# A change to a kernel

A Trainium2 kernel in Tile. Each change is traced through the code before it is run; then its result is given, and at the end why.

## The inputs

From the reference program:

~~~python
D_MODEL = 1024
BATCH = 1
SEQ = 256
DEPTH = 2
CTX_LEN = 256
GRID_W = 64
N_Q_HEADS = 8
N_KV_HEADS = 2
HEAD_DIM = 64
ATTN_WIDTH = N_Q_HEADS * HEAD_DIM
KV_WIDTH = N_KV_HEADS * HEAD_DIM
Q_BLOCK = 128
ROPE_THETA = 10000.0
LRU_WIDTH = 512
LRU_BLOCKS = 8
LRU_BLOCK = LRU_WIDTH // LRU_BLOCKS
CONV_WIDTH = 4
LRU_C = 8.0
N_DIRS = 2
MIX_WIDTH = ATTN_WIDTH + LRU_WIDTH
IN_WIDTH = ATTN_WIDTH + 2 * KV_WIDTH + 2 * LRU_WIDTH
N_EXPERTS = 16
N_EXPERT_GROUPS = 4
EXPERTS_PER_GROUP = N_EXPERTS // N_EXPERT_GROUPS
TOP_K = 2
D_EXPERT = 512
N_MOD = 6
NORM_EPS = 1e-6
kernel_name = "hybrid_gqa_rglru_grouped_moe_dit"
_drawn_inputs = setup_inputs
def setup_inputs(seed: int = 0) -> dict:
    key = jax.random.key(seed)
    ks = jax.random.split(key, 32)
    f32 = jnp.float32
    D = D_MODEL
    def nrm(k, shape, scale):
        return jax.random.normal(k, shape, f32) * scale
    a_pow = jax.random.uniform(ks[16], (DEPTH, N_DIRS, LRU_WIDTH), f32, minval=0.9, maxval=0.999)
    a_base = a_pow ** (1.0 / LRU_C)
    lru_lambda = jnp.log(a_base) - jnp.log1p(-a_base)
    return {
        "x": nrm(ks[0], (BATCH, SEQ, D), 1.0),
        "c": nrm(ks[1], (BATCH, D), 1.0),
        "ctx": nrm(ks[2], (BATCH, CTX_LEN, D), 1.0),
        "c_ctx": nrm(ks[3], (D,), 1.0),
        "ada_w": nrm(ks[4], (DEPTH, D, N_MOD * D), 0.5 * D ** -0.5),
        "ada_b": nrm(ks[5], (DEPTH, N_MOD * D), 0.02),
        "norm1_g": 1.0 + nrm(ks[6], (DEPTH, D), 0.02),
        "w_in": nrm(ks[7], (DEPTH, D, IN_WIDTH), D ** -0.5),
        "q_norm_g": 1.0 + nrm(ks[8], (DEPTH, HEAD_DIM), 0.02),
        "k_norm_g": 1.0 + nrm(ks[9], (DEPTH, HEAD_DIM), 0.02),
        "conv_w": nrm(ks[10], (DEPTH, CONV_WIDTH, LRU_WIDTH), CONV_WIDTH ** -0.5),
        "conv_b": nrm(ks[11], (DEPTH, LRU_WIDTH), 0.02),
        "lru_wa": nrm(ks[12], (DEPTH, N_DIRS, LRU_BLOCKS, LRU_BLOCK, LRU_BLOCK), LRU_BLOCK ** -0.5),
        "lru_ba": nrm(ks[13], (DEPTH, N_DIRS, LRU_WIDTH), 0.1),
        "lru_wx": nrm(ks[14], (DEPTH, N_DIRS, LRU_BLOCKS, LRU_BLOCK, LRU_BLOCK), LRU_BLOCK ** -0.5),
        "lru_bx": nrm(ks[15], (DEPTH, N_DIRS, LRU_WIDTH), 0.1),
        "lru_lambda": lru_lambda,
        "attn_out_g": 1.0 + nrm(ks[17], (DEPTH, ATTN_WIDTH), 0.02),
        "lru_out_g": 1.0 + nrm(ks[18], (DEPTH, LRU_WIDTH), 0.02),
        "w_out": nrm(ks[19], (DEPTH, MIX_WIDTH, D), MIX_WIDTH ** -0.5),
        "norm2_g": 1.0 + nrm(ks[20], (DEPTH, D), 0.02),
        "router_w": nrm(ks[21], (D, N_EXPERTS), D ** -0.5),
        "router_b": nrm(ks[22], (N_EXPERTS,), 0.01),
        "exp_w_gate": nrm(ks[23], (DEPTH, N_EXPERTS, D, D_EXPERT), D ** -0.5),
        "exp_w_up": nrm(ks[24], (DEPTH, N_EXPERTS, D, D_EXPERT), D ** -0.5),
        "exp_w_down": nrm(ks[25], (DEPTH, N_EXPERTS, D_EXPERT, D), D_EXPERT ** -0.5),
        "final_g": 1.0 + nrm(ks[26], (D,), 0.02),
    }
def setup_inputs(seed=0):
    import zlib
    import numpy as np
    out = dict(_drawn_inputs(seed))
    spreads = {}
    factors = {'q_norm_g': 4.987,
     'k_norm_g': 3.853,
     'lru_ba': 8.0,
     'attn_out_g': 2.997,
     'lru_out_g': 4.079,
     'final_g': 2.777}
    for name, (base, spread) in spreads.items():
        noise = np.random.default_rng([zlib.crc32(name.encode()), seed]).standard_normal(out[name].shape)
        drawn = base * np.exp(spread * noise) if base else spread * noise
        out[name] = __import__('jax').numpy.asarray(drawn.astype(out[name].dtype))
    for name, factor in factors.items():
        out[name] = (out[name] * factor).astype(out[name].dtype)
    return out
~~~

## The kernel

This version passes the check below. Parts that the changes do not touch are left out, as marked.

~~~python
import contextlib
from contextlib import ExitStack
import numpy as np
import concourse.bacc as bacc
import concourse.bass as bass
import concourse.tile as tile
from concourse import bass_utils, mybir
from concourse._compat import with_exitstack
from concourse.masks import make_identity
F32 = mybir.dt.float32
BF16 = mybir.dt.bfloat16
I32 = mybir.dt.int32
AF = mybir.ActivationFunctionType
OP = mybir.AluOpType
AX = mybir.AxisListType
P = 128
D = 1024
KC = D // P
S = 256
T = 512
DEPTH = 2
NE = 16
# ... lines 23 to 28 stand in the diff
VOFF = {}
_o = 0
for _l in range(DEPTH):
    for _n, _w in _VL:
        VOFF[_n, _l] = _o
        _o += _w
VC = _o
_o += 16
VRW = _o
_o += KC * NE
VRB = _o
_o += NE
NV = _o
# ... lines 42 to 48 stand in the diff
def _consts():
    c = {}
    i = np.arange(P)
    c["tri"] = (i[:, None] < i[None, :]).astype(np.float32)
    rot = np.zeros((P, P))
    for m in range(P):
        if (m % 32) < 16:
            rot[m + 16, m] = -1.0
        else:
            rot[m - 16, m] = 1.0
    c["rot"] = rot
    c["blk"] = (i[:, None] // 64 == i[None, :] // 64)
    hsel = np.zeros((P, 32))
    hsel[:64, 0] = 1
    hsel[64:, 1] = 1
    c["hsel"] = hsel
    arsel = np.zeros((P, 64))
    arsel[:, 0] = 1
# ... lines 67 to 77 stand in the diff
    inv = (np.float32(10000.0) ** (-np.arange(0, 32, 2, dtype=np.float32) / np.float32(32))).astype(np.float32)
    cc = np.arange(P) % 64
    ang = np.where((cc // 32 == 0)[:, None], r[None, :] * inv[cc % 16][:, None], col[None, :] * inv[cc % 16][:, None])
    ang = ang.astype(np.float32)
    c["cos"] = np.cos(ang)
    c["sin"] = np.sin(ang)
    out = np.zeros((P, NCST), np.float32)
    for n, (o, w) in COFF.items():
        out[:, o:o + w] = np.asarray(c[n], np.float32)
    return out
@with_exitstack
def backbone(ctx: ExitStack, tc: tile.TileContext, a: dict):
    nc = tc.nc
    pe, act, dve, pool = nc.tensor, nc.scalar, nc.vector, nc.gpsimd
    def mm(out, lhsT, rhs, start, stop):
        pe.matmul(out, lhsT, rhs, start=start, stop=stop)
    const = ctx.enter_context(tc.tile_pool(name="const", bufs=1))
    wpool = ctx.enter_context(tc.tile_pool(name="wpool", bufs=4))
    dram = ctx.enter_context(tc.tile_pool(name="dram", bufs=1, space=bass.MemoryType.DRAM))
    pp = {}
    def psum_pool(stack, name, **bufs):
        pp["pool"] = stack.enter_context(tc.tile_pool(name=name, bufs=1, space=bass.MemoryType.PSUM, reuse_waits="tile"))
        pp["bufs"] = bufs
    def psb(name, tag, n=512):
        t = pp["pool"].tile([P, 512], F32, name=name, tag=tag, bufs=pp["bufs"][tag])
        return t[:, 0:n]
    def ps_mm(name, n=512):
        return psb(name, "mm", n)
    def ps_tr(name):
        return psb(name, "tr")
# ... lines 108 to 110 left out
    ident_t = const.tile([P, P], F32, name="ident")
    make_identity(nc, ident_t[:])
    ident = ident_t[:]
    nc.sync.dma_start(vec[:], a["vec"])
    for t in range(4):
        src = a["ctx"] if t < 2 else a["x"]
        nc.sync.dma_start(xtok[:, t, :], src[0, (t % 2) * P:(t % 2 + 1) * P, :])
    def C(n):
        o, w = COFF[n]
        return cst[:, o:o + w]
# ... lines 121 to 131 left out
    def load_ada(l, g):
        src = a["ada_w"][l].rearrange("(p k) n -> p k n", k=KC)
        out = []
        for h in range(4):
            t = wchunk(f"ada{l}_{g}_{h}").rearrange("p (k n) -> p k n", k=2)
            nc.sync.dma_start(t, src[:, 2 * h:2 * h + 2, g * 2048:(g + 1) * 2048])
            out.append(t)
        ada_w[l, g] = out
    def load_win(l, lo, n):
        src = a["w_in"][l].rearrange("(k p) n -> p k n", p=P)
        t = wchunk(f"win{l}_{lo}")[:, 0:KC * n].rearrange("p (k n) -> p k n", k=KC)
        nc.sync.dma_start(t, src[:, :, lo:lo + n])
        return t
    def load_wout(l, h):
        t = wchunk(f"wout{l}_{h}").rearrange("p (k n) -> p k n", k=KC)
# ... lines 147 to 151 left out
    def load_expert(l, e):
        g = wchunk(f"wg{l}_{e}").rearrange("p (k n) -> p k n", k=8)
        u = wchunk(f"wu{l}_{e}").rearrange("p (k n) -> p k n", k=8)
        d = wchunk(f"wd{l}_{e}").rearrange("p (k n) -> p k n", k=4)
        nc.sync.dma_start(g, a["exp_w_gate"][l, e].rearrange("(p k) n -> p k n", k=8))
        nc.sync.dma_start(u, a["exp_w_up"][l, e].rearrange("(p k) n -> p k n", k=8))
        nc.sync.dma_start(d, a["exp_w_down"][l, e].rearrange("(p k) n -> p k n", k=4))
        return g, u, d
    load_ada(0, 0)
# ... lines 161 to 163 left out
    act.activation(csil[:, :, 0:2], vec[:, VC:VC + 16].rearrange("p (k r) -> p k r", r=2), AF.Silu)
    rw = const.tile([P, KC, 32], F32, name="rw")
    pool.memset(rw[:], 0.0)
    pool.tensor_copy(rw[:, :, 0:NE], vec[:, VRW:VRW + KC * NE].rearrange("p (k e) -> p k e", e=NE))
# ... lines 168 to 170 left out
    pool.tensor_copy(tri[:], C("tri"))
    vals = const.tile([P, 4, NE, 6], BF16, name="vals")
    for t in range(4):
        pool.tensor_copy(vals[:, t, :, 0], C("slot")[:, 0:1].broadcast_to([P, NE]))
        pool.tensor_copy(vals[:, t, :, 1], C("slot")[:, 1 + t:2 + t].broadcast_to([P, NE]))
    sp8 = const.tile([P, 16], F32, name="sp8")
    nsp8 = const.tile([P, 16], F32, name="nsp8")
    with tc.tile_pool(name="spt", bufs=1) as sp:
        x = sp.tile([P, 16], F32, name="sx")
# ... lines 180 to 183 left out
        t = sp.tile([P, 16], F32, name="st")
# ... lines 185 to 210 left out
    rows = {}
    def ada_mm(l, g, tmp, keep=None):
        ws = ada_w.pop((l, g))
        ps = psb("pada", "ada")
        for k in range(KC):
            w = ws[k // 2]
            for j in range(4):
                mm(ps[32 * j:32 * j + 32, :], csil[:, k, :], w[:, k % 2, j * 512:(j + 1) * 512], k == 0, k == KC - 1)
        sb = (keep or tmp).tile([P, 512], F32, name=f"adas{l}{g}", tag=f"adas{g}" if keep else "adas", bufs=1)
        if g == 0:
            dve.tensor_copy(sb[:], ps)
            pt = ps_tr("padt")
            for i in range(4):
                pe.transpose(pt[:, i * P:(i + 1) * P], sb[:, i * P:(i + 1) * P], ident)
            v = pt.rearrange("p (i j r) -> p j i r", j=4, r=32)
            b = V("ada_b", l, 0, 16).rearrange("p (j i) -> p j i", j=4)
            for r in range(2):
                o = mod[l][:, r, :].rearrange("p (j i) -> p j i", j=4)
                dve.tensor_tensor(o, v[:, :, :, r], b, op=OP.add)
                dve.scalar_tensor_tensor(A1[l][:, r, :], mod[l][:, r, 8:16], 1.0, V("n1", l, 0, 8), op0=OP.add, op1=OP.mult)
            return
        b = tmp.tile([P, 512], F32, name="adab", tag="adab", bufs=1)
        pool.memset(b[:], 0.0)
        for r in range(2):
            nc.gpsimd.dma_start(b[r::32, :], a["ada_b"][l, g * 2048:(g + 1) * 2048].rearrange("(j n) -> j n", j=4))
        dve.tensor_tensor(sb[:], ps, b[:], op=OP.add)
        if g == 2:
            for r in range(2):
                nc.gpsimd.dma_start(b[r:r + 64:32, :], a["norm2_g"][l].rearrange("(j n) -> j n", j=2))
            dve.scalar_tensor_tensor(sb[0:64, :], sb[0:64, :], 1.0, b[0:64, :], op0=OP.add, op1=OP.mult)
        rows[l, g, 0] = sb
        if l == 0:
            pw = ps_tr("pswap")
            mm(pw, C("swap"), sb[:], True, True)
            sw = (keep or tmp).tile([P, 512], F32, name=f"adax{l}{g}", tag=f"adax{g}" if keep else "adax", bufs=1)
            act.copy(sw[:], pw)
            rows[l, g, 1] = sw
    def bcast(l, i, t, rs):
        for q, r in enumerate(rs):
            for h in range(2):
                j = 2 * (i % 2) + h
                pool.partition_broadcast(t[:, q, h * 512:(h + 1) * 512], rows[l, 1 + i // 2, r][32 * j:32 * j + 1, :])
    def rsqrt_small(y, m, t):
        dve.tensor_scalar(y.bitcast(I32), m.bitcast(I32), 1, None, op0=OP.logical_shift_right)
        dve.tensor_scalar(y.bitcast(I32), y.bitcast(I32), -1, 0x5F3759DF, op0=OP.mult, op1=OP.add)
        for _ in range(3):
# ... lines 257 to 269 left out
        t = tmp.tile([P, 512], F32, name="nt", tag="t2", bufs=5)
# ... lines 271 to 303 left out
    def mixer(l, hp, R):
        last = l == DEPTH - 1
# ... lines 306 to 309 left out
        st = ExitStack()
        tmp = st.enter_context(tc.tile_pool(name=f"mx{l}", bufs=1))
# ... lines 312 to 332 left out
        ps = proj(wkv, 0)
        act.copy(kT[:], ps)
        vt = tmp.tile([P, 4, P], F32, name="vt", bufs=1)
        pv = ps_mm("pv")
# ... lines 337 to 344 left out
            dve.tensor_tensor(t1[:], ps, C("sin"), op=OP.mult)
            dve.tensor_tensor(x, x, C("cos"), op=OP.mult)
# ... lines 347 to 349 left out
        ps = ps_mm("pks")
# ... lines 351 to 377 left out
        for grp in range(2):
            r_, i_, th_ = {}, {}, {}
            for c in (2 * grp, 2 * grp + 1):
                for d in range(2):
                    for g in range(2):
                        ps = ps_tr("pgate")
                        mm(ps, bd[:, (d * 2 + g) * 4 + c, :], uc[:, c, :], True, True)
# ... lines 385 to 387 left out
            for (c, d), r in r_.items():
                o = 8 * l + 4 * d + c
                th = lp.tile([P, T], F32, name="th", tag="gate", bufs=12)
                act.activation(th[:], r[:], AF.Tanh, scale=sp8[:, o:o + 1])
                th_[c, d] = th
                dve.tensor_tensor(i_[c, d][:], i_[c, d][:], uc[:, c, :], op=OP.mult)
            for (c, d), r in r_.items():
                o = 8 * l + 4 * d + c
                act.activation(r[:], r[:], AF.Exp, scale=nsp8[:, o:o + 1])
# ... lines 397 to 417 left out
        act.copy(qs[:, 0:nq], pqs[:, 0:nq])
        pt = ps_tr("pqt")
        nt = nq // P
        for t in range(nt):
            pe.transpose(pt[:, t * P:(t + 1) * P], qs[:, t * P:(t + 1) * P], ident)
        qss = tmp.tile([P, nt, 4, 2], F32, name="qss", bufs=1)
        dve.tensor_copy(qss[:], pt[:, 0:nq].rearrange("p (t j r) -> p t j r", j=4, r=32)[:, :, :, 0:2])
        qr = rstd_tok(qss[:], 64, tmp, [P, nt, 4, 2], "q")
        dve.tensor_scalar(qr[:], qr[:], 0.125, None, op0=OP.mult)
        bc = st.enter_context(tc.tile_pool(name=f"bc{l}", bufs=1))
        rs = (0,) if last else (0, 1)
        g1b = bc.tile([P, len(rs), D], F32, name="g1b")
        a2b = bc.tile([P, len(rs), D], F32, name="a2b")
        b2b = bc.tile([P, len(rs), D], F32, name="b2b")
        def scores(s, j, qt):
# ... lines 433 to 435 left out
            sc = [psb("psc", "sc", nk) for h in range(2)]
            for h in range(2):
                b = slice(64 * h, 64 * h + 64)
                mm(sc[h], qT[b, j, o:o + P], kT[b, 0:nk], True, True)
            out = []
            for h in range(2):
                mx = tmp.tile([P, 1], F32, name="mx", tag="mx", bufs=6)
                dve.tensor_reduce(mx[:], sc[h], axis=AX.X, op=OP.max)
# ... lines 444 to 446 left out
                act.activation(Pm[:, 0:nk], sc[h], AF.Exp, bias=mx[:], scale=qr[:, ti, j, h:h + 1], accum_out=sm[:])
                out.append((Pm, sm))
            return out
        def probs(s, j, qt, pm, PT):
            nk = T if s else S
            for h in range(2):
# ... lines 453 to 455 left out
                pt = ps_tr("ppt")
                for kc in range(nk // P):
                    pe.transpose(pt[:, kc * P:(kc + 1) * P], Pm[:, kc * P:(kc + 1) * P], ident)
                act.copy(PT[h][:, 0:nk // P, :], pt[:, 0:nk].rearrange("p (c q) -> p c q", q=P))
        def values(s, j, qt, PT):
            nkc = (T if s else S) // P
            pav = ps_mm("pav", P)
            for kc in range(nkc):
                for h in range(2):
                    b = slice(64 * h, 64 * h + 64)
                    mm(pav[b, :], vt[:, kc, b], PT[h][:, kc, :], kc == 0, kc == nkc - 1)
            act.copy(qT[:, j, s * S + qt * P:s * S + (qt + 1) * P], pav)
        def gb_chunk(c):
            ps = proj(wgb, c * P, q0)
            g = t2("gel")
            act.activation(g[:, 0:nq], ps, AF.Gelu_apprx_tanh)
            x = rec[:, c, q0:]
            dve.tensor_tensor(x, x, g[:, 0:nq], op=OP.mult)
        def stat(c, src, g, i):
            x = src[:, c, q0:]
            sq = t2("sqr")
# ... lines 477 to 482 stand in the diff
            cur = nxt
            if i + 1 < len(units):
                nxt = scores(*units[i + 1])
# ... lines 486 to 502 stand in the diff
        for t in range(nt):
            pe.transpose(pt[:, t * P:(t + 1) * P], ars[:, t * P:(t + 1) * P], ident)
        ass = tmp.tile([P, nt, 2], F32, name="ass", bufs=1)
        dve.tensor_reduce(ass[:], pt[:, 0:nq].rearrange("p (t j r) -> p t r j", j=4, r=32)[:, :, 0:2, :], axis=AX.X, op=OP.add)
        ar = rstd_tok(ass[:], 512, tmp, [P, nt, 2], "ar")
        ada_mm(l, 2, tmp, R)
        bcast(l, 2, a2b, rs)
        n = nq
        h2d[l] = dram.tile([2 * n, 512], F32, name=f"h2d{l}")
        yd[l] = dram.tile([4 * n, 512], F32, name=f"yd{l}")
        h2v = h2d[l][:].rearrange("(t p h) c -> t p (h c)", p=P, h=2)
        ss2 = tmp.tile([P, 4, 2], F32, name="ss2", bufs=1)
        plg = psb("plog", "sc")
        for t in range(nt):
            tt = t0 + t
            ri = 0 if tt >= 2 else 1
            for h in range(2):
                cs = slice(h * 512, (h + 1) * 512)
                pa, pr = ps_mm("pwa"), psb("pwr", "sc")
                x = xtok[:, tt, cs]
                for c in range(4):
                    mm(pa, qT[:, c, tt * P:(tt + 1) * P], wo[h][:, c, :], c == 0, c == 3)
                for c in range(4):
                    mm(pr, rec[:, c, tt * P:(tt + 1) * P], wo[h][:, 4 + c, :], c == 0, c == 3)
                y = t2("yw")
                dve.scalar_tensor_tensor(y[:], pa, ar[:, t, 0:1], g1b[:, ri, cs], op0=OP.mult, op1=OP.mult)
                dve.tensor_tensor(x, x, y[:], op=OP.add)
                y = t2("yw")
                dve.scalar_tensor_tensor(y[:], pr, ar[:, t, 1:2], g1b[:, ri, cs], op0=OP.mult, op1=OP.mult)
# ... lines 532 to 541 left out
            dve.scalar_tensor_tensor(hv, xa[:].rearrange("t (p k) -> t p k", k=KC), r[:, 0:1],
                                     b2b[:, ri, :].rearrange("t (p k) -> t p k", k=KC), op0=OP.mult, op1=OP.add)
            nc.gpsimd.dma_start(h2v[t], h2[:].rearrange("t k p -> t (k p)"))
            for h in range(2):
                pt = ps_tr("ph2")
                for k in range(4):
                    pe.transpose(pt[:, k * P:(k + 1) * P], h2[:, 4 * h + k, :], ident)
                hc = t2("h2T")
                act.copy(hc[:], pt)
                for k in range(4):
                    mm(plg[32 * k:32 * k + 32, t * P:(t + 1) * P], rw[:, 4 * h + k, :], hc[:, k * P:(k + 1) * P], h == 0, h == 1)
        lgT = t2("lgT")
        act.copy(lgT[:, 0:n], plg[:, 0:n])
        pt = ps_tr("plt")
        for t in range(nt):
            pe.transpose(pt[:, t * P:(t + 1) * P], lgT[:, t * P:(t + 1) * P], ident)
        lg = R.tile([P, nt, NE], F32, name="lg")
        dve.tensor_reduce(lg[:], pt[:, 0:n].rearrange("p (t j e) -> p t e j", j=4, e=32)[:, :, 0:NE, :], axis=AX.X, op=OP.add)
        st.close()
        return lg
    h2d = {}
    yd = {}
    rt_all = {}
    def route(l, lg, Q, R):
        last = l == DEPTH - 1
        n = S if last else T
        nt = n // P
        G4 = [P, nt, 4]
        E16 = [P, nt, NE]
        sc = Q.tile(E16, F32, name="sc")
        act.activation(sc[:], lg[:], AF.Sigmoid)
        bi = Q.tile(E16, F32, name="bi")
        dve.tensor_tensor(bi[:], sc[:], vec[:, VRB:VRB + NE].unsqueeze(1).broadcast_to(E16), op=OP.add)
        b5 = bi[:].rearrange("p t (q r) -> p (t q) r", r=2)
        hi = Q.tile([P, nt, 4, 2], F32, name="hi")
        lo = Q.tile([P, nt, 4, 2], F32, name="lo")
        dve.tensor_tensor(hi[:].rearrange("p t g c -> p (t g c)"), b5[:, :, 0], b5[:, :, 1], op=OP.max)
        dve.tensor_tensor(lo[:].rearrange("p t g c -> p (t g c)"), b5[:, :, 0], b5[:, :, 1], op=OP.min)
        s23 = Q.tile([P, nt, 4, 2], F32, name="s23")
        dve.tensor_tensor(s23[:], hi[:], lo[:], op=OP.add)
        gs = Q.tile(G4, F32, name="gs")
        dve.tensor_tensor(gs[:], hi[:, :, :, 0], hi[:, :, :, 1], op=OP.add)
        dve.tensor_tensor(gs[:], gs[:], s23[:, :, :, 0], op=OP.max)
        dve.tensor_tensor(gs[:], gs[:], s23[:, :, :, 1], op=OP.max)
        gm = Q.tile([P, nt], F32, name="gm")
        dve.tensor_reduce(gm[:], gs[:], axis=AX.X, op=OP.max)
        eq = Q.tile(G4, F32, name="eq")
        dve.tensor_tensor(eq[:], gs[:], gm[:].unsqueeze(2).broadcast_to(G4), op=OP.is_equal)
        dve.tensor_tensor(eq[:], eq[:], C("rev")[:, 0:4].unsqueeze(1).broadcast_to(G4), op=OP.mult)
        dve.tensor_reduce(gm[:], eq[:], axis=AX.X, op=OP.max)
        dve.tensor_tensor(eq[:], eq[:], gm[:].unsqueeze(2).broadcast_to(G4), op=OP.is_equal)
        mb = Q.tile(E16, F32, name="mb")
        big = Q.tile(G4, F32, name="big")
        dve.tensor_scalar(big[:], eq[:], 1.0, 1e30, op0=OP.subtract, op1=OP.mult)
        dve.tensor_tensor(mb[:].rearrange("p t (g c) -> p (t g) c", c=4), bi[:].rearrange("p t (g c) -> p (t g) c", c=4),
                          big[:].rearrange("p t g -> p (t g)").unsqueeze(2).broadcast_to([P, nt * 4, 4]), op=OP.add)
        oh = []
        rev = C("rev").unsqueeze(1).broadcast_to(E16)
        for c in range(2):
            m = Q.tile([P, nt], F32, name=f"m{c}")
            o = Q.tile(E16, F32, name=f"oh{c}")
            mbc = m[:].unsqueeze(2).broadcast_to(E16)
            dve.tensor_reduce(m[:], mb[:], axis=AX.X, op=OP.max)
            dve.tensor_tensor(o[:], mb[:], mbc, op=OP.is_equal)
            dve.tensor_tensor(o[:], o[:], rev, op=OP.mult)
            dve.tensor_reduce(m[:], o[:], axis=AX.X, op=OP.max)
            dve.tensor_tensor(o[:], o[:], mbc, op=OP.is_equal)
            if c == 0:
                dve.scalar_tensor_tensor(mb[:], o[:], -4e30, mb[:], op0=OP.mult, op1=OP.add)
            oh.append(o)
        wc = Q.tile(E16, F32, name="wc")
        wa = Q.tile(E16, F32, name="wa")
        ws = Q.tile([P, nt], F32, name="ws")
        A = Q.tile(E16, F32, name="A")
        dve.tensor_tensor(A[:], oh[0][:], oh[1][:], op=OP.add)
        dve.tensor_tensor(wa[:], sc[:], A[:], op=OP.mult)
        dve.tensor_reduce(ws[:], wa[:], axis=AX.X, op=OP.add)
        dve.reciprocal(ws[:], ws[:])
        dve.tensor_tensor(wc[:], wa[:], ws[:].unsqueeze(2).broadcast_to(E16), op=OP.mult)
        Ab = Q.tile(E16, BF16, name="Ab")
        dve.tensor_copy(Ab[:], A[:])
        pr = ps_mm("prank")
        for t in range(nt):
            o = pr[:, t * NE:(t + 1) * NE]
            mm(o, tri[:], Ab[:, t, :], True, t == 0)
            for t2 in range(t):
                mm(o, onesb[:], Ab[:, t2, :], False, t2 == t - 1)
        for t in range(nt):
            mm(pr[:, 64:64 + NE], onesb[:], Ab[:, t, :], t == 0, t == nt - 1)
        rk = R.tile(E16, F32, name="rk")
        dve.scalar_tensor_tensor(rk[:], pr[:, 0:nt * NE].rearrange("p (t e) -> p t e", e=NE), 1.0, A[:], op0=OP.add, op1=OP.mult)
# ... lines 633 to 645 stand in the diff
        oi = R.tile([P, NE + 1], I32, name="oi")
        dve.tensor_copy(oi[:], ov[:])
        jf = Q.tile(E16, F32, name="jf")
        dve.tensor_tensor(jf[:], A[:], rev, op=OP.mult)
        jm = Q.tile([P, nt], F32, name="jm")
        dve.tensor_reduce(jm[:], jf[:], axis=AX.X, op=OP.max)
        dve.tensor_tensor(jf[:], jf[:], jm[:].unsqueeze(2).broadcast_to(E16), op=OP.is_equal)
        dve.tensor_tensor(jf[:], A[:], jf[:], op=OP.subtract)
        dve.tensor_scalar(vals[:, 0:nt, :, 2], jf[:], 2.0 * n, None, op0=OP.mult)
        w1 = Q.tile(E16, F32, name="w1")
        dve.tensor_copy(vals[:, 0:nt, :, 3], wc[:])
        dve.tensor_tensor(w1[:], wc[:], vals[:, 0:nt, :, 3], op=OP.subtract)
# ... lines 658 to 812 stand in the diff
            for e in range(NE):
# ... lines 814 to 831 stand in the diff
        v = yd[l][:].rearrange("(j t p h) c -> j t p (h c)", j=2, p=P, h=2)
        nc.gpsimd.dma_start(dst, v[j, t])
# ... lines 834 to 840 stand in the diff
        lg = mixer(0, hp, R)
        with tc.tile_pool(name="rq0", bufs=1) as Q:
            route(0, lg, Q, R)
    pst.close()
    psum_pool(pst, "pmo0", **MOE)
    tmp = ro0.enter_context(tc.tile_pool(name="mo0", bufs=1))
    wx["pool"] = ro0.enter_context(tc.tile_pool(name="wx0", bufs=4, side="right"))
# ... lines 848 to 855 stand in the diff
        if t % 2 == 0:
            yy = yp.tile([P, 2, 2, D], F32, name="yc", tag="w")
        y = yy[:, t % 2]
        for j in range(2):
            ytile(0, t, j, y[:, j, :])
        dve.tensor_tensor(y[:, 0, :], y[:, 0, :], y[:, 1, :], op=OP.add)
        dve.tensor_tensor(y[:, 0, :], y[:, 0, :], g2b[:, 0 if t >= 2 else 1, :], op=OP.mult)
        dve.tensor_tensor(xtok[:, t, :], xtok[:, t, :], y[:, 0, :], op=OP.add)
# ... lines 864 to 866 left out
    ro1 = ExitStack()
    R = ro1.enter_context(tc.tile_pool(name="ro1", bufs=1))
    with tc.tile_pool(name="hp1", bufs=1, side="right") as hp:
        lg = mixer(1, hp, R)
        with tc.tile_pool(name="rq1", bufs=1) as Q:
            route(1, lg, Q, R)
    pst.close()
    psum_pool(pst, "pmo1", **MOE)
# ... lines 875 to 885 stand in the diff
    yy = wx["pool"].tile([P, 2, 2, D], F32, name="yc1", tag="w")
    ys = [yy[:, t] for t in range(2)]
    for j in range(2):
        for t in range(2):
            ytile(1, t, j, ys[t][:, j, :])
    for t in range(2):
        x = xtok[:, 2 + t, :]
        for j in range(2):
# ... lines 894 to 901 left out
def kernel(x, c, ctx, c_ctx, ada_w, ada_b, norm1_g, w_in, q_norm_g, k_norm_g,
# ... lines 903 to 905 left out
    def f(v):
        return np.ascontiguousarray(np.asarray(v))
# ... lines 908 to 912 left out
    vec = np.zeros((P, NV), ada_b_.dtype)
    def put(o, arr):
        vec[:, o:o + arr.shape[1]] = arr
    for l in range(DEPTH):
        put(VOFF["ada_b", l], ada_b_[l, 0:2048].reshape(16, P).T)
        put(VOFF["n1", l], n1[l].reshape(8, P).T)
        put(VOFF["qg", l], np.tile(qg[l], 2)[:, None])
        put(VOFF["kg", l], np.tile(kg[l], 2)[:, None])
# ... lines 921 to 927 left out
    put(VC, np.stack([f(c)[0].reshape(P, KC), f(c_ctx).reshape(P, KC)], axis=-1).reshape(P, 16))
    put(VRW, f(router_w).reshape(P, KC * NE))
    put(VRB, np.broadcast_to(f(router_b)[None], (P, NE)))
    lw = np.stack([f(lru_wa), f(lru_wx)], axis=2).reshape(DEPTH, 2, 2, 4, 2, 64, 64)
    lruw = np.ascontiguousarray(lw.transpose(4, 5, 0, 1, 2, 3, 6).reshape(P, DEPTH * 16 * 64))
    ins = {"x": f(x), "ctx": f(ctx), "vec": vec, "cst": _consts(), "lruw": lruw, "ada_w": f(ada_w),
# ... lines 934 to 937 left out
    for n, v in ins.items():
        aps[n] = nc.dram_tensor(n + "_dram", v.shape, mybir.dt.from_np(v.dtype), kind="ExternalInput").ap()
# ... lines 940 to 944 left out
    r = bass_utils.run_bass_kernel_spmd(nc, [{n + "_dram": v for n, v in ins.items()}], core_ids=[0])
    return np.asarray(r.results[0]["out_0_dram"]).reshape(1, S, D)
~~~

## The check

Each version is built for the chip and then run in the instruction-level simulator with its race detector on. The run must end, and the outputs must be finite and agree with the reference within bounds. A version can fail by a data race, a semaphore race, a deadlock, NaN or inf, wrong values, a read of memory that it has not written, or a refusal by the build. The simulator fills memory that was never written with NaN and refuses most reads of bytes that still belong to an earlier tile. Tile gives a tile its slot at its first write; tiles of one tag take their slots in the order in which the code first writes them, while other ready work may be reordered; a deadlock over slots is found when the kernel is built.

## Change 1, to the kernel above

~~~diff
--- before.py
+++ after.py
@@ -23,6 +23,7 @@
 DE = 512
 EPS = 1e-6
 NB = 64
+ORDERED = {mybir.EngineType.PE, mybir.EngineType.Pool, mybir.EngineType.DVE, mybir.EngineType.Activation}
 LRU_C = 8.0
 _VL = [("ada_b", 16), ("n1", 8), ("qg", 1), ("kg", 1), ("cw", 16), ("cb", 4),
        ("ba", 8), ("bx", 8), ("lam", 8), ("ag", 4), ("lg", 4)]
@@ -42,7 +43,7 @@
 COFF = {}
 _o = 0
 for _n, _w in [("tri", 128), ("rot", 128), ("blk", 128), ("hsel", 32), ("arsel", 64), ("swap", 128),
-               ("iota", 192), ("rev", 16), ("thr", 8), ("slot", 8), ("half", 1), ("cos", 256), ("sin", 256)]:
+               ("iota", 512), ("rev", 16), ("thr", 16), ("slot", 8), ("half", 2), ("cos", 256), ("sin", 256)]:
     COFF[_n] = (_o, _w)
     _o += _w
 NCST = _o
@@ -67,11 +68,11 @@
     arsel[:, 33] = 1
     c["arsel"] = arsel
     c["swap"] = np.eye(P)[i ^ 1]
-    c["iota"] = np.broadcast_to(np.arange(192)[None], (P, 192))
+    c["iota"] = np.broadcast_to(np.concatenate([i % 64] + [64 + 32 * b + i % 32 for b in range(3)])[None], (P, 512))
     c["rev"] = np.broadcast_to((16 - np.arange(16))[None], (P, 16))
-    c["thr"] = np.broadcast_to((64 * (1 + np.arange(8)))[None], (P, 8))
+    c["thr"] = np.broadcast_to((64 + 32 * np.arange(16))[None], (P, 16))
     c["slot"] = np.stack([2 * i] + [0 * i + 256 * t - 65536 for t in range(4)] + [0 * i] * 3, axis=1)
-    c["half"] = 65536 + (i >= 64)[:, None]
+    c["half"] = np.stack([65536 + i // 64, 131072 + i // 32], axis=1)
     pos = np.arange(S)
     r = (pos // 64).astype(np.float32)
     col = (pos % 64).astype(np.float32)
@@ -477,6 +478,9 @@
             act.activation(sq[:, 0:nq], x, AF.Square)
             mm(par[32 * c:32 * c + 32, 0:nq], C("arsel")[:, 32 * i:32 * i + 32], sq[:, 0:nq], i == 0, i == 1)
             dve.tensor_scalar(x, x, V(g, l, c), None, op0=OP.mult)
+        ada_mm(l, 1, tmp)
+        bcast(l, 0, g1b, rs)
+        bcast(l, 1, b2b, rs)
         units = [(s, j, qt) for j in range(4) for s in ((1,) if last else (1, 0)) for qt in range(2)]
         nxt = scores(*units[0])
         for i, (s, j, qt) in enumerate(units):
@@ -486,17 +490,17 @@
             PT = [bc.tile([P, 4, P], F32, name=f"PT{h}", tag="PT", bufs=4) for h in range(2)]
             probs(s, j, qt, cur, PT)
             values(s, j, qt, PT)
+            if l == 0 and i == 3:
+                load_ada(1, 0)
+                ada_mm(1, 0, tmp)
         for c in range(4):
             gb_chunk(c)
-        ada_mm(l, 1, tmp)
+        load_ada(l, 2)
         par = ps_mm("par")
         for i, (src, g) in enumerate(((qT, "ag"), (rec, "lg"))):
             for c in range(4):
                 stat(c, src, g, i)
-        bcast(l, 0, g1b, rs)
-        bcast(l, 1, b2b, rs)
         wo = [load_wout(l, h) for h in range(2)]
-        load_ada(l, 2)
         ars = t2("ars")
         act.copy(ars[:, 0:nq], par[:, 0:nq])
         pt = ps_tr("part")
@@ -633,13 +637,13 @@
         dve.tensor_scalar(rk[:], rk[:], 1.0, None, op0=OP.subtract)
         cnt = Q.tile([P, NE], F32, name="cnt")
         dve.tensor_copy(cnt[:], pr[:, 64:64 + NE])
-        gt = Q.tile([P, NE, 8], F32, name="gt")
-        dve.tensor_tensor(gt[:], cnt[:].unsqueeze(2).broadcast_to([P, NE, 8]),
-                          C("thr").unsqueeze(1).broadcast_to([P, NE, 8]), op=OP.is_gt)
+        gt = Q.tile([P, NE, 16], F32, name="gt")
+        dve.tensor_tensor(gt[:], cnt[:].unsqueeze(2).broadcast_to([P, NE, 16]),
+                          C("thr").unsqueeze(1).broadcast_to([P, NE, 16]), op=OP.is_gt)
         dve.tensor_reduce(cnt[:], gt[:], axis=AX.X, op=OP.add)
-        nbk = 2 if last else 3
+        nx = 2 if last else 3
         ov = Q.tile([P, NE + 1], F32, name="ov")
-        dve.tensor_scalar(ov[:, 0:NE], cnt[:], float(nbk - 1), 0.0, op0=OP.subtract, op1=OP.max)
+        dve.tensor_reduce(ov[:, 0:NE], gt[:, :, nx::2], axis=AX.X, op=OP.add)
         dve.tensor_reduce(ov[:, NE:NE + 1], ov[:, 0:NE], axis=AX.X, op=OP.add)
         ci = R.tile([P, NE], I32, name="ci")
         dve.tensor_copy(ci[:], cnt[:])
@@ -658,155 +662,208 @@
         dve.tensor_copy(vals[:, 0:nt, :, 4], w1[:])
         dve.tensor_tensor(w1[:], w1[:], vals[:, 0:nt, :, 4], op=OP.subtract)
         dve.tensor_copy(vals[:, 0:nt, :, 5], w1[:])
-        rt_all[l] = dict(rk=rk, ci=ci, oi=oi, nt=nt, n=n, nbk=nbk)
-    def slot_info(l, tmp, e, nb, rbase):
+        rt_all[l] = dict(rk=rk, ci=ci, oi=oi, nt=nt, n=n, nx=nx)
+    def slot_info(l, tmp, e, nx, rbase):
         n = rt_all[l]["n"]
         nt = n // P
-        oh = tmp.tile([P, nt, nb * NB], BF16, name="oh", tag=f"oh{nb}", bufs=1)
+        nb = 1 + nx
+        oh = tmp.tile([P, nt, nb * P], BF16, name="oh", tag=f"oh{nb}", bufs=1)
         for t in range(nt):
-            dve.tensor_scalar(oh[:, t, :], C("iota")[:, 0:nb * NB], rbase[:, t:t + 1], None, op0=OP.is_equal)
+            dve.tensor_scalar(oh[:, t, :], C("iota")[:, 0:nb * P], rbase[:, t:t + 1], None, op0=OP.is_equal)
         pt = ps_tr("pslot")
         for b in range(nb):
             for t in range(nt):
-                mm(pt[0:NB, b * 6:b * 6 + 6], oh[:, t, b * NB:(b + 1) * NB], vals[:, t, e, :], t == 0, t == nt - 1)
-        pv = pt[0:NB, 0:6 * nb].rearrange("p (b c) -> p b c", c=6)
+                mm(pt[:, b * 6:b * 6 + 6], oh[:, t, b * P:(b + 1) * P], vals[:, t, e, :], t == 0, t == nt - 1)
         f = tmp.tile([P, nb, 6], F32, name="sf", tag=f"sf{nb}", bufs=2)
-        act.copy(f[0:64], pv)
-        dve.tensor_copy(f[64:128], pv)
-        g = tmp.tile([P, nb], F32, name="sg_", tag=f"sg_{nb}", bufs=2)
-        gi = tmp.tile([P, nb], I32, name="sgi", tag=f"sgi{nb}", bufs=4)
-        si = tmp.tile([P, nb], I32, name="ssi", tag=f"ssi{nb}", bufs=6)
+        act.copy(f[:], pt[:, 0:6 * nb].rearrange("p (b c) -> p b c", c=6))
+        g = tmp.tile([P, 2, nb], F32, name="sg_", tag=f"sg_{nb}", bufs=2)
+        gs = tmp.tile([P, 2, nb], I32, name="sgs", tag=f"sgs{nb}", bufs=6)
         w = tmp.tile([P, nb], F32, name="sw", tag=f"sw{nb}", bufs=6)
-        dve.scalar_tensor_tensor(g[:], f[:, :, 0], C("half"), f[:, :, 1], op0=OP.add, op1=OP.add)
-        dve.tensor_copy(gi[:], g[:])
-        dve.tensor_tensor(si[:], g[:], f[:, :, 2], op=OP.add)
-        dve.tensor_tensor(w[:], f[:, :, 3], f[:, :, 4], op=OP.add)
-        dve.tensor_tensor(w[:], w[:], f[:, :, 5], op=OP.add)
-        return gi, si, w
+        dve.tensor_tensor(g[:, 0, :], f[:, :, 0], f[:, :, 1], op=OP.add)
+        dve.tensor_tensor(g[:, 1, :], g[:, 0, :], f[:, :, 2], op=OP.add)
+        dve.tensor_scalar(gs[:, :, 0], g[:, :, 0], C("half")[:, 0:1], None, op0=OP.add)
+        if nx:
+            dve.tensor_scalar(gs[:, :, 1:], g[:, :, 1:], 2.0, C("half")[:, 1:2], op0=OP.mult, op1=OP.add)
+        dve.tensor_reduce(w[:], f[:, :, 3:6], axis=AX.X, op=OP.add)
+        return gs, w
     def moe(l, tmp, R, g2h=None):
         last = l == DEPTH - 1
         r = rt_all[l]
         nt, n = r["nt"], r["n"]
         rk, ci, oi = r["rk"], r["ci"], r["oi"]
-        nbk = r["nbk"]
-        xgs = {b: [tmp.tile([P, 512], F32, name=f"xg{b}_{i}") for i in range(2 if b < 2 else 1)] for b in range(nbk)}
-        for b in range(nbk):
-            for x in xgs[b]:
-                pool.memset(x[:], 0.0)
-        cps = {n_: psb(f"c{n_}", n_) for n_ in ("cg", "cd")}
-        for t in cps.values():
-            dve.memset(t, 0.0)
+        nx = r["nx"]
+        xg0 = [tmp.tile([P, 512], F32, name=f"xg0_{i}") for i in range(2)]
+        xgx = [[tmp.tile([P, 256], F32, name=f"xgx{b}_{i}") for i in range(2)] for b in range(nx)]
+        for i in range(2):
+            pool.memset(xg0[i][:], 0.0)
+            for b in range(nx):
+                pool.memset(xgx[b][i][:], 0.0)
+        cps = {}
+        for n_ in ("cg", "cd"):
+            t = [psb(f"c{n_}{i}", n_) for i in range(2)]
+            for x in t:
+                dve.memset(x, 0.0)
+            cps[n_] = [t[0][:, 0:256], t[0][:, 256:512], t[1][:, 0:256]]
         xg, xt, hid, hidT, info = {}, {}, {}, {}, {}
         scats = []
-        def gather(gi, x):
-            pool.indirect_dma_start(out=x[:], out_offset=None, in_=h2d[l][:],
-                                    in_offset=bass.IndirectOffsetOnAxis(ap=gi, axis=0),
-                                    bounds_check=2 * n - 1, oob_is_err=False)
-            return x
-        def tg(nm, b):
-            return nm + ("0" if b == 0 else "c")
-        def xtrans(x, b):
+        h2x = h2d[l][:].rearrange("r (q c) -> (r q) c", q=2)
+        ydx = yd[l][:].rearrange("r (q c) -> (r q) c", q=2)
+        def gather(idx, x, src):
+            pool.indirect_dma_start(out=x[:], out_offset=None, in_=src,
+                                    in_offset=bass.IndirectOffsetOnAxis(ap=idx, axis=0),
+                                    bounds_check=src.shape[0] - 1, oob_is_err=False)
+        def scatter(y, idx, dst):
+            st = pool.indirect_dma_start(out=dst, out_offset=bass.IndirectOffsetOnAxis(ap=idx, axis=0),
+                                         in_=y, in_offset=None, bounds_check=dst.shape[0] - 1, oob_is_err=False)
+            for o in scats:
+                tc.declare_no_dep(st.ins, o.ins, reason="rows of other slots")
+            scats.append(st)
+        def xtrans0(x):
             pt = ps_tr("pxg")
             for k in range(4):
                 pe.transpose(pt[:, k * P:(k + 1) * P], x[:, k * P:(k + 1) * P], ident)
-            o = tmp.tile([P, 4, P], F32, name="xgT", tag=tg("xgT", b), bufs=2)
+            o = tmp.tile([P, 4, P], F32, name="xgT", tag="xgT", bufs=1)
             dve.tensor_copy(o[:], pt.rearrange("p (k s) -> p k s", k=4))
             return o
-        def gu_mm(ps, x, w):
+        def up0(ps, x, w):
             for k in range(8):
                 sx = x[:, k % 4, 64 * (k // 4):64 * (k // 4) + 64]
                 mm(ps[0:64, :], sx, w[0][:, k, :], k == 0, k == 7)
                 mm(ps[64:128, :], sx, w[1][:, k, :], k == 0, k == 7)
-        def act_mul(ps, b):
+        def hid0(ps):
             sg = tmp.tile([P, 512], F32, name="sg", tag="sg", bufs=2)
             act.activation(sg[64:128, :], ps[0:64, :], AF.Silu)
-            h = tmp.tile([NB, 4, P], F32, name="hid", tag=tg("hid", b), bufs=2)
+            h = tmp.tile([64, 4, P], F32, name="hid", tag="hid", bufs=2)
             dve.tensor_tensor(h[:].rearrange("s k p -> s p k"), sg[64:128, :].rearrange("s (p k) -> s p k", k=4),
                               ps[64:128, :].rearrange("s (p k) -> s p k", k=4), op=OP.mult)
             return h
-        def htrans(h, b):
+        def htrans0(h):
             pt = ps_tr("phd")
             for k in range(4):
-                pe.transpose(pt[:, k * NB:(k + 1) * NB], h[:, k, :], ident[0:NB, 0:NB])
-            o = tmp.tile([P, 4, NB], F32, name="hidT", tag=tg("hidT", b), bufs=2)
-            act.copy(o[:], pt[:, 0:4 * NB].rearrange("p (k s) -> p k s", k=4))
+                pe.transpose(pt[:, k * 64:(k + 1) * 64], h[:, k, :], ident[0:64, 0:64])
+            o = tmp.tile([P, 4, 64], F32, name="hidT", tag="hidT", bufs=1)
+            act.copy(o[:], pt[:, 0:256].rearrange("p (k s) -> p k s", k=4))
             return o
-        def dn_mm(ps, h, w):
+        def down0(ps, h, w):
             for k in range(4):
                 for q in range(2):
                     mm(ps[64 * q:64 * q + 64, :], h[:, k, :], w[2][:, k, q * 512:(q + 1) * 512], k == 0, k == 3)
-        def weigh(ps, wt):
-            y = tmp.tile([P, 512], F32, name="ysb", tag="ysb", bufs=3)
+        def weigh0(ps, wt):
+            y = tmp.tile([P, 512], F32, name="ysb", tag="ysb", bufs=2)
             if last:
-                dve.scalar_tensor_tensor(y[:], ps, wt, g2h[:], op0=OP.mult, op1=OP.mult)
+                dve.scalar_tensor_tensor(y[:], ps, wt, g2h[0][:], op0=OP.mult, op1=OP.mult)
             else:
                 act.activation(y[:], ps, AF.Copy, scale=wt)
             return y
-        def scatter(y, si):
-            st = pool.indirect_dma_start(out=yd[l][:], out_offset=bass.IndirectOffsetOnAxis(ap=si, axis=0),
-                                         in_=y[:], in_offset=None, bounds_check=4 * n - 1, oob_is_err=False)
-            for o in scats:
-                tc.declare_no_dep(st.ins, o.ins, reason="rows of other slots")
-            scats.append(st)
+        def xtransx(b, i):
+            pt = ps_tr("pxx")
+            for k in range(2):
+                pe.transpose(pt[:, k * P:(k + 1) * P], xgx[b][i][:, k * P:(k + 1) * P], ident)
+            o = tmp.tile([P, 2, P], F32, name="xxT", tag=f"xxT{b}", bufs=1)
+            dve.tensor_copy(o[:], pt[:, 0:256].rearrange("p (k s) -> p k s", k=2))
+            return o
+        def upx(b, x, w):
+            ps = cps["cg"][b]
+            for k in range(8):
+                sx = x[:, k % 2, 32 * (k // 2):32 * (k // 2) + 32]
+                for m in range(2):
+                    for q in range(2):
+                        wv = w[m][:, k, :].rearrange("p (c i) -> p i c", i=4)[:, 2 * q:2 * q + 2, :]
+                        o = ps[64 * m + 32 * q:64 * m + 32 * q + 32, :].rearrange("p (i c) -> p i c", i=2)
+                        mm(o, sx, wv, k == 0, k == 7)
+        def hidx(b):
+            ps = cps["cg"][b]
+            sg = tmp.tile([P, 256], F32, name="sgx", tag="sg", bufs=2)
+            act.activation(sg[64:128, :], ps[0:64, :], AF.Silu)
+            h = tmp.tile([64, 2, P], F32, name="hix", tag="hix", bufs=3)
+            dve.tensor_tensor(h[:].rearrange("s k p -> s (k p)"), sg[64:128, :], ps[64:128, :], op=OP.mult)
+            return h
+        def htransx(h, b):
+            pt = ps_tr("phx")
+            for k in range(2):
+                pe.transpose(pt[:, k * 64:(k + 1) * 64], h[:, k, :], ident[0:64, 0:64])
+            o = tmp.tile([P, 2, 64], F32, name="hixT", tag=f"hixT{b}", bufs=1)
+            act.copy(o[:], pt[:, 0:128].rearrange("p (k s) -> p k s", k=2))
+            return o
+        def downx(b, h, w):
+            ps = cps["cd"][b]
+            for k in range(4):
+                for c in range(4):
+                    mm(ps[32 * c:32 * c + 32, :], h[:, k % 2, 32 * (k // 2):32 * (k // 2) + 32],
+                       w[2][:, k, c * 256:(c + 1) * 256], k == 0, k == 3)
+        def weighx(b, wt):
+            y = tmp.tile([P, 256], F32, name="yx", tag="yx", bufs=4)
+            if last:
+                dve.scalar_tensor_tensor(y[:], cps["cd"][b], wt, g2h[1][:], op0=OP.mult, op1=OP.mult)
+            else:
+                act.activation(y[:], cps["cd"][b], AF.Copy, scale=wt)
+            return y
+        nv = {}
+        def value(eng, e):
+            if (eng, e) not in nv:
+                nv[eng, e] = nc.values_load(ci[0:1, e:e + 1], engines=[eng], min_val=0, max_val=16)
+            return nv[eng, e]
+        def extras(eng, e, f):
+            v = value(eng, e)
+            def go(b):
+                if b < nx:
+                    with tc.If(v > b, preferred_fallthrough_block=False):
+                        f(b)
+                        go(b + 1)
+            go(0)
+        PEe, Pe = mybir.EngineType.PE, mybir.EngineType.Pool
         W = {}
+        def infos(e):
+            if e < NE:
+                info[e] = slot_info(l, tmp, e, nx, rk[:, :, e])
+        def gathers(e):
+            if e < NE:
+                gs = info[e][0]
+                gather(gs[:, 0, 0:1], xg0[e % 2], h2d[l][:])
+                extras(Pe, e, lambda b: gather(gs[:, 0, 1 + b:2 + b], xgx[b][e % 2], h2x))
+        def xtranses(e):
+            if e < NE:
+                xt[e] = [xtrans0(xg0[e % 2])] + [xtransx(b, e % 2) for b in range(nx)]
+        def up_stage(e):
+            if e < NE:
+                ps = psb("pgu", "mm")
+                up0(ps, xt[e][0], W[e])
+                extras(PEe, e, lambda b: upx(b, xt[e][1 + b], W[e]))
+                hid[e] = [hid0(ps)] + [hidx(b) for b in range(nx)]
+        def htranses(e):
+            if e < NE:
+                hidT[e] = [htrans0(hid[e][0])] + [htransx(hid[e][1 + b], b) for b in range(nx)]
+        def down_stage(e):
+            gs, w = info[e]
+            ps = psb("pdn", "mm")
+            down0(ps, hidT[e][0], W[e])
+            extras(PEe, e, lambda b: downx(b, hidT[e][1 + b], W[e]))
+            y = [weigh0(ps, w[:, 0:1])] + [weighx(b, w[:, 1 + b:2 + b]) for b in range(nx)]
+            scatter(y[0][:], gs[:, 1, 0:1], yd[l][:])
+            extras(Pe, e, lambda b: scatter(y[1 + b][:], gs[:, 1, 1 + b:2 + b], ydx))
         for e in range(2):
             W[e] = load_expert(l, e)
-        def values(eng):
-            return [nc.values_load(ci[0:1, e:e + 1], engines=[eng], min_val=0, max_val=8) for e in range(NE)]
-        nbp, nbg = values(mybir.EngineType.PE), values(mybir.EngineType.Pool)
-        def cond(v, b):
-            return tc.If(v > b - 1, preferred_fallthrough_block=False) if b else contextlib.nullcontext()
-        def infos(e):
-            if e < NE:
-                info[e] = slot_info(l, tmp, e, nbk, rk[:, :, e])
-        def gathers(e):
-            if e < NE:
-                for b in range(nbk):
-                    with cond(nbg[e], b):
-                        xg[e, b] = gather(info[e][0][:, b:b + 1], xgs[b][e % len(xgs[b])])
-        def xtranses(e):
-            if e < NE:
-                for b in range(nbk):
-                    xt[e, b] = xtrans(xg.pop((e, b)), b)
-        def up_stage(e):
-            if e < NE:
-                for b in range(nbk):
-                    ps = cps["cg"] if b else ps_mm("pgu")
-                    with cond(nbp[e], b):
-                        gu_mm(ps, xt[e, b], W[e])
-                    hid[e, b] = act_mul(ps, b)
-        def htranses(e):
-            if e < NE:
-                for b in range(nbk):
-                    hidT[e, b] = htrans(hid.pop((e, b)), b)
-        def down_stage(e):
-            for b in range(nbk):
-                ps = cps["cd"] if b else ps_mm("pdn")
-                with cond(nbp[e], b):
-                    dn_mm(ps, hidT.pop((e, b)), W[e])
-                y = weigh(ps, info[e][2][:, b:b + 1])
-                with cond(nbg[e], b):
-                    scatter(y, info[e][1][:, b:b + 1])
-        infos(0)
-        gathers(0)
-        infos(1)
-        gathers(1)
-        xtranses(0)
-        up_stage(0)
-        xtranses(1)
-        infos(2)
-        gathers(2)
-        htranses(0)
-        infos(3)
-        for e in range(NE):
-            up_stage(e + 1)
-            xtranses(e + 2)
-            gathers(e + 3)
-            down_stage(e)
-            htranses(e + 1)
-            infos(e + 4)
-            if e + 2 < NE:
-                W[e + 2] = load_expert(l, e + 2)
+        with tc.manual_schedule(engines=ORDERED):
+            infos(0)
+            gathers(0)
+            infos(1)
+            gathers(1)
+            xtranses(0)
+            up_stage(0)
+            infos(2)
+            xtranses(1)
+            gathers(2)
+            htranses(0)
+            infos(3)
+            for e in range(NE):
+                if e + 2 < NE:
+                    W[e + 2] = load_expert(l, e + 2)
+                up_stage(e + 1)
+                xtranses(e + 2)
+                gathers(e + 3)
+                down_stage(e)
+                htranses(e + 1)
+                infos(e + 4)
         base = tmp.tile([P, 1], F32, name="base")
         anyv = nc.values_load(oi[0:1, NE:NE + 1], min_val=0, max_val=64)
         with tc.If(anyv > 0, preferred_fallthrough_block=False):
@@ -814,18 +871,20 @@
                 ov = nc.values_load(oi[0:1, e:e + 1], min_val=0, max_val=8)
                 with tc.If(ov > 0, preferred_fallthrough_block=False):
                     w = load_expert(l, e)
-                    dve.memset(base[:], float(NB * nbk))
+                    dve.memset(base[:], float(NB + 32 * nx))
                     with tc.For_i(0, ov, 1):
                         rb = tmp.tile([P, nt], F32, name="rbg", tag="rbg", bufs=1)
                         dve.tensor_scalar(rb[:], rk[:, :, e], base[:, 0:1], None, op0=OP.subtract)
-                        o = slot_info(l, tmp, e, 1, rb)
-                        x = xtrans(gather(o[0][:], xgs[0][0]), 0)
-                        ps = ps_mm("pgu")
-                        gu_mm(ps, x, w)
-                        h = htrans(act_mul(ps, 0), 0)
-                        ps = ps_mm("pdn")
-                        dn_mm(ps, h, w)
-                        scatter(weigh(ps, o[2][:]), o[1][:])
+                        gs, wt = slot_info(l, tmp, e, 0, rb)
+                        gather(gs[:, 0, 0:1], xg0[0], h2d[l][:])
+                        x = xtrans0(xg0[0])
+                        ps = psb("pgu", "mm")
+                        up0(ps, x, w)
+                        h = htrans0(hid0(ps))
+                        ps = psb("pdn", "mm")
+                        down0(ps, h, w)
+                        y = weigh0(ps, wt[:])
+                        scatter(y[:], gs[:, 1, 0:1], yd[l][:])
                         dve.tensor_scalar(base[:], base[:], float(NB), None, op0=OP.add)
     yv = {}
     def ytile(l, t, j, dst):
@@ -834,7 +893,7 @@
     ro0 = ExitStack()
     R = ro0.enter_context(tc.tile_pool(name="ro0", bufs=1))
     MIX = dict(mm=2, tr=2, sc=3, ada=1)
-    MOE = dict(mm=3, tr=2, cg=1, cd=1, ada=1)
+    MOE = dict(mm=2, tr=2, cg=2, cd=2)
     pst = ExitStack()
     psum_pool(pst, "pmx0", **MIX)
     with tc.tile_pool(name="hp0", bufs=1, side="right") as hp:
@@ -848,8 +907,6 @@
     wx["i"] = 0
     moe(0, tmp, R)
     yp, wx["pool"] = wx["pool"], None
-    load_ada(1, 0)
-    ada_mm(1, 0, tmp)
     g2b = yp.tile([P, 2, D], F32, name="g2b", tag="w")
     bcast(0, 3, g2b, (0, 1))
     for t in range(4):
@@ -875,11 +932,14 @@
     tmp = ro1.enter_context(tc.tile_pool(name="mo1", bufs=1))
     fg = tmp.tile([P, D], F32, name="fg")
     nc.gpsimd.dma_start(fg[:], a["final_g"].partition_broadcast(P))
-    g2h = tmp.tile([P, 512], F32, name="g2h")
-    g2t = tmp.tile([P, 512], F32, name="g2t", tag="ysb", bufs=3)
-    pool.partition_broadcast(g2h[:], rows[1, 2, 0][64:65, :])
-    pool.partition_broadcast(g2t[:], rows[1, 2, 0][96:97, :])
-    pool.tensor_copy(g2h[64:128, :], g2t[64:128, :])
+    g2h = [tmp.tile([P, w], F32, name=f"g2h{w}") for w in (512, 256)]
+    g2t = tmp.tile([P, 512], F32, name="g2t", tag="ysb", bufs=2)
+    for h in range(2):
+        pool.partition_broadcast(g2t[:], rows[1, 2, 0][64 + 32 * h:65 + 32 * h, :])
+        pool.tensor_copy(g2h[0][64 * h:64 * h + 64, :], g2t[64 * h:64 * h + 64, :])
+        for q in range(2):
+            o = slice(64 * h + 32 * q, 64 * h + 32 * q + 32)
+            pool.tensor_copy(g2h[1][o, :], g2t[o, 256 * q:256 * q + 256])
     wx["pool"] = ro1.enter_context(tc.tile_pool(name="wx1", bufs=4, side="right"))
     wx["i"] = 0
     moe(1, tmp, R, g2h)
~~~

### Trace

1. Hunks in diff order.
   - Constants: `ORDERED`; `iota` 512 columns, `thr` 16, `half` 2.
   - Mixer: `ada_mm(l, 1)` and two `bcast` calls go before the units; `load_ada(1, 0)`/`ada_mm(1, 0)` go inside unit 3 of layer 0; `load_ada(l, 2)` goes ahead of `wo`.
   - Route: 16 thresholds, `ov` taken from a strided slice of `gt`.
   - Expert stage: one 64-slot block plus `nx` (3 or 2) 32-slot blocks, shared PSUM banks `cg`/`cd`, nested Ifs, a manual order, an earlier weight load.
   - Overflow loop: renamed helpers.
   - PSUM: `MOE = dict(mm=2, tr=2, cg=2, cd=2)`. Layer 1: `g2h` becomes two tiles.

2. Constants. `iota` has 128 + 3·128 = 512 columns: `i % 64`, then 64..95, 96..127 and 128..159, each repeated four times. `cst` grows by 320+8+1 = 329 columns, 1316 bytes. The printed users of `iota`, `thr` and `half` are all rewritten.

3. Is `rows[l, 1, r]` there when the moved `bcast` reads it? `ada_mm(l, 1, tmp)` stands one line above and sets it. Where `load_ada(l, 1)` stands is left out; its pop now happens earlier, which only frees slots sooner. `g1b`, `b2b` and `rs` are created before `scores`.

4. Does `ada_mm(1, 0, tmp)` at i=3 collide on `adas`, one slot? The slot's earlier tile is `rows[0, 1, 0]`, last read by `bcast(l, 1, b2b, rs)`, now ahead of the loop. Group 2 uses `adas2` in `R`. PSUM tag `ada` exists in `MIX`, so its removal from `MOE` leaves no printed user behind.

5. Do weight chunks deadlock in the mixer? `wpool` has four slots, and `wgb` can hold one until `gb_chunk`. Chunks 0..2 of `load_ada(1, 0)` take three; chunk 3 needs chunk 0 released, which follows the k=0,1 matmuls, and those read only chunk 0 and `csil`. After the units, `load_ada(l, 2)` takes slots first and `wo` waits for `ada_mm(l, 2)`, which reads no `wo`. There is no cycle. The body of `wchunk` is left out.

6. Route. `cnt` counts thresholds 64, 96, ... exceeded, so `v > b` means block b is needed. At most 14 are exceeded for 512 tokens, inside `max_val=16`. For nx=3, `gt[:, :, 3::2]` holds 160, 224, ...: one overflow trip per 64 beyond 160, matching `base = 64+96`. For nx=2 it starts at 128, matching 64+64. Both give 7 columns, inside `max_val=8`.

7. Indices. A filled slot has g = 2·tok − 65536. Block 0 adds 65536 + p//64, giving 2·tok + half, a row of `h2d`. Extras compute 2g + 131072 + p//32 = 4·tok + quarter, a row of the 256-wide view with 4n rows. For scatter, `f[:, :, 2]` adds 2n for the second choice, which doubles to 4n in the 8n-row view. An empty slot yields at least 65536 or 131072, beyond every bound, and is skipped. fp32 holds these integers exactly; the bf16 entries −65536..−64768 are multiples of 256 needing 8 bits.

8. Extra-block layout, gather side. Partition 32Q+s holds columns 256Q.., which are k = 2Q and 2Q+1 since `h2` is stored k-major. `xtransx` puts k%2 on the middle axis; `upx` reads `x[:, k % 2, 32 * (k // 2):...]`, the same element.
   On the output side, `wv` takes hidden 4c+i for i = 2q, 2q+1 into rows 64m+32q; after `hidx` and `htransx`, column 32q+s of slice i%2 holds hidden chunk 2q+i%2. `downx` reads `h[:, k % 2, 32 * (k // 2):...]`, which agrees. Output quarter c lands on partitions 32c, matching p//32.

9. Do blocks 0 and 1, halves of one bank, break each other's accumulation? The Trainium skill's PSUM page says a starting matmul clears written bits over the whole bank on the quadrants it writes. Within `upx` the four interleaved groups (m, q) sit in quadrants 0..3, one each. Block 1 starts only after block 0's k=7, inside its nested If, and clearing bits leaves block 0's data. The same holds for `downx`, with c as quadrant. All contract over K=128, so there is one row tile. `hidx` runs after all `upx`, and Tile orders same-bank accesses by two engines.

10. What does a skipped block read? `dve.memset(x, 0.0)` fills all four banks and `pool.memset` fills `xg0` and `xgx`, so later stale contents are finite. Weights are zero for empty slots and their scatter rows are out of bounds.

11. Does the manual order starve a one-slot tag? `xgT`/`xxT`: `up_stage(e+1)` precedes `xtranses(e+2)`. `hidT`/`hixT`: `down_stage(e)` precedes `htranses(e+1)`. `hix`: three are made in `up_stage(e+1)`, and expert e's three were consumed at the end of the previous trip. `yx`: three of four before the scatters. `gs`: five live at most of six. `xg0[(e+3)%2]` was last read by `xtranses(e+1)` one trip earlier. The last trips are guarded by `if e < NE`.

12. Weight slots at trip e: `wd(e)` plus three of e+1 plus three of e+2 is 7 chunks, against 4 in `wpool` and 4 in `wx`. Gate and up of e were finished by `up_stage(e)` one trip earlier. Any slot awaited is released by code standing earlier.

13. Registers. `value` is called before the If in `extras`, so first loads are unconditional: `gathers(e)` for Pool, `up_stage(e)` for PE. The later stages reuse them.

14. Operands. `hidx` has one SBUF and one PSUM input, both starting at partition 64. Writes to PSUM by compute are fp32. GpSimd touches SBUF and DRAM only. PSUM banks: 2+2+2+2 = 8. Expert tiles total about 38 KiB, where the old ones took about 42; growth elsewhere is 1.3 KiB plus 1 KiB for `g2h`.

15. `g2h[1]`: rows 64h+32q take `g2t[o, 256 * q:...]` from broadcast row 64+32h, that is quarter 2h+q, as `downx` needs. `g2t` is rewritten for h=1 after h=0's copies, a hazard that Tile tracks.

16. `declare_no_dep` covers scatters through both views. Each (token, choice) belongs to exactly one slot, and halves or quarters go to distinct rows, so no bytes are shared.

17. Weighing: no step leaves a fault open. The riskiest new access is the half-bank sharing in `cg`/`cd`, closed by `mm(o, sx, wv, k == 0, k == 7)` completing one block before the next starts. Remaining doubt lies in `tc.manual_schedule` with nested Ifs and the unseen `wchunk`. The version is expected to pass.

Verdict before the run: it passes the check (chance of passing: 75 in 100).

### Result

The version passed the check.

## Why change 1 passed

A near version deadlocked:

~~~text
DeadlockException: Deadlock detected!
Tile adab_1650 (needed by I-1651, InstMemset from kernel.py::234) is waiting for a slot of tag 'adab' (without tag= or offset=, a tile's tag is its name) of pool 'mx0' (bufs=1); all of that tag's slots are held by adab_1526.
Tile ada1_0_0_1392 (needed by I-1393, InstDMACopy from kernel.py::138) is waiting for a slot of tag 'w' of pool 'wpool' (bufs=4); all of that tag's slots are held by ada0_1_0_323, ada0_1_1_325, ada0_1_2_327, ada0_1_3_329.
If the tiles on a line above must be live at the same time, raise bufs= for their tag or give some of them another tag.
  line 1002, in kernel: with tile.TileContext(nc) as tc:
~~~

From that version to this one:

~~~diff
--- before.py
+++ after.py
@@ -479,4 +479,7 @@
             mm(par[32 * c:32 * c + 32, 0:nq], C("arsel")[:, 32 * i:32 * i + 32], sq[:, 0:nq], i == 0, i == 1)
             dve.tensor_scalar(x, x, V(g, l, c), None, op0=OP.mult)
+        ada_mm(l, 1, tmp)
+        bcast(l, 0, g1b, rs)
+        bcast(l, 1, b2b, rs)
         units = [(s, j, qt) for j in range(4) for s in ((1,) if last else (1, 0)) for qt in range(2)]
         nxt = scores(*units[0])
@@ -488,18 +491,15 @@
             probs(s, j, qt, cur, PT)
             values(s, j, qt, PT)
-        if l == 0:
-            load_ada(1, 0)
-            ada_mm(1, 0, tmp)
+            if l == 0 and i == 3:
+                load_ada(1, 0)
+                ada_mm(1, 0, tmp)
         for c in range(4):
             gb_chunk(c)
-        ada_mm(l, 1, tmp)
+        load_ada(l, 2)
         par = ps_mm("par")
         for i, (src, g) in enumerate(((qT, "ag"), (rec, "lg"))):
             for c in range(4):
                 stat(c, src, g, i)
-        bcast(l, 0, g1b, rs)
-        bcast(l, 1, b2b, rs)
         wo = [load_wout(l, h) for h in range(2)]
-        load_ada(l, 2)
         ars = t2("ars")
         act.copy(ars[:, 0:nq], par[:, 0:nq])
~~~

The place most likely to break was the prefetch of layer 1's first modulation weights inside layer 0's mixer. `wpool` has `bufs=4`, and one `load_ada` writes four chunks.

In the near version, `load_ada(1, 0)` and `ada_mm(1, 0, tmp)` stood before `ada_mm(l, 1)`. The message shows `ada1_0_0_1392` waiting for a slot of tag `w` while `ada0_1_0_323` to `ada0_1_3_329` hold all four. Only `ada_mm(0, 1)` reads and releases those. Its `pada` tile takes PSUM tag `ada`, whose tiles take their slots in the order in which the code first writes them, and so has to follow the `pada` of `ada_mm(1, 0)`, whose matmuls need the chunks that cannot load. That PSUM link is likely; the message does not name it.

The `adab` line fits. `adab_1526` is likely group 1's bias tile, already set but held until its add can read `ps`; `adab_1650` is likely group 2's.

In this version `ada_mm(l, 1, tmp)` precedes the units and the prefetch sits at `i == 3`, so the four `ada0_1` chunks can be released first. The deciding rule, first writes of a tag in code order, is the stated Tile rule; the slot counts come from the code and the message.

The trace in hindsight. The forecast was right. Step 5 asked the deciding question but worked with `wgb` ("can hold one"), a guess since `wchunk` and that load are left out. It never named the four `ada0_1` chunks that the near run shows holding every `wpool` slot. Step 3 had the saving fact, that the earlier pop "only frees slots sooner", without seeing that the prefetch depends on it.

One figure of step 14 is false: "Expert tiles total about 38 KiB". The large layer-0 tiles sum to 42,496 bytes, 41.5 KiB, against 43,008 before. Its "growth elsewhere" also leaves out `gt`, which is 512 bytes larger in `Q`.

The pass settles, for the checker, the doubts about `tc.manual_schedule` with nested Ifs and about the unseen `wchunk`. It proves nothing about a chip.

To carry over. When a weight prefetch moves ahead of other users of a slot pool, list which tiles hold every slot at that point, and check that their last readers do not have to wait for the prefetch, including through the code order of first writes in any PSUM tag both share.
